# A change to a kernel

A Trainium2 kernel in Tile. Each change is traced through the code before it is run; then its result is given, and at the end why.

## The inputs

From the reference program:

~~~python
D_MODEL = 1024
BATCH = 1
SEQ = 1024
DEPTH = 2
N_EVEN = (DEPTH + 1) // 2
N_ODD = DEPTH // 2
EPS = 1e-6
DA_HEADS = 4
DA_HEAD_DIM = 64
DA_V_DIM = 2 * DA_HEAD_DIM
DA_QK_WIDTH = DA_HEADS * 2 * DA_HEAD_DIM
DA_V_WIDTH = DA_HEADS * DA_V_DIM
ROPE_THETA = 10000.0
Q_BLOCK = 128
SG_GROUPS = 4
SG_CHUNK = 128
SG_GROUP_DIM = 128
SG_WIDTH = SG_GROUPS * SG_GROUP_DIM
AB_IN_WIDTH = 2 * DA_QK_WIDTH + DA_V_WIDTH + 2 * SG_WIDTH
AB_OUT_WIDTH = DA_V_WIDTH + SG_WIDTH
CONV_INNER = D_MODEL
CONV_WIDTH = 31
FFN_HIDDEN = 2816
FFN_CONV_WIDTH = 3
kernel_name = "hybrid_diffattn_sgmlp_conformer_convffn"
_first_inputs = setup_inputs
_narrow_inputs = setup_inputs
~~~

The reference program's inputs, by name, type and shape:

~~~text
x: float32 [1, 1024, 1024]
norm_mix_g: float32 [2, 1024]
norm_ffn_g: float32 [2, 1024]
ab_w_in: float32 [1, 1024, 2560]
ab_w_out: float32 [1, 1024, 1024]
diff_lq1: float32 [1, 64]
diff_lk1: float32 [1, 64]
diff_lq2: float32 [1, 64]
diff_lk2: float32 [1, 64]
diff_subln_g: float32 [1, 128]
sg_ln_g: float32 [1, 512]
sg_ln_b: float32 [1, 512]
sg_w: float32 [1, 4, 128, 128]
sg_b: float32 [1, 4, 128]
conv_w_in: float32 [1, 1024, 2048]
conv_b_in: float32 [1, 2048]
conv_dw_w: float32 [1, 31, 1024]
conv_dw_b: float32 [1, 1024]
conv_ln_g: float32 [1, 1024]
conv_ln_b: float32 [1, 1024]
conv_w_out: float32 [1, 1024, 1024]
conv_b_out: float32 [1, 1024]
ffn_w_up: float32 [2, 1024, 5632]
ffn_dw_w: float32 [2, 3, 5632]
ffn_dw_b: float32 [2, 5632]
ffn_w_down: float32 [2, 2816, 1024]
final_norm_g: float32 [1024]
~~~

## The kernel

This version passes the check below.

~~~python
from contextlib import ExitStack
import numpy as np
import concourse.bass as bass
import concourse.tile as tile
from concourse import mybir
from concourse._compat import with_exitstack
from concourse.masks import make_identity
F32 = mybir.dt.float32
F32R = mybir.dt.float32r
I32 = mybir.dt.int32
BF16 = mybir.dt.bfloat16
AF = mybir.ActivationFunctionType
ALU = mybir.AluOpType
AX = mybir.AxisListType
PSUM = bass.MemoryType.PSUM
DRAM = bass.MemoryType.DRAM
P = 128
S = 1024
D = 1024
NT = S // P
DT = D // P
CH = 512
NCH = S // CH
TPC = CH // P
EPS = 1e-6
HID = 2816
HT = HID // P
CW = 31
PAD = CW - 1
NEG = -1e30
LAMBDA_INIT = 0.2
ROOT_K = 1.0 / (16 * 1.000313 ** 2)
ROOT_MAGIC = float(0x1FBB4F2E)
COL_ENGINES = ((("act", "dve"),) * 2, (("act", "pool"),) * 2)
DOWN_ENGINES = (("act", "pool"), ("act", "pool"))
PH_ENGINES = (("act", "dve"), ("act", "dve"))
POOL_TAPS = 7
WRAW = 4
WHL = 8
ROWS = 5
PRE0, PRE0_LATE = 6, 2
PRE1, PRE1_LATE = 8, 2
DP = HT // 2
DEPTH = 3
S2 = 5
S4 = 3
YB = 12
@with_exitstack
def trunk_kernel(ctx: ExitStack, tc: tile.TileContext, x, norm_mix_g, norm_ffn_g, ab_w_in, ab_w_out,
                 diff_lq1, diff_lk1, diff_lq2, diff_lk2, diff_subln_g, sg_ln_g, sg_ln_b, sg_w, sg_b,
                 conv_w_in, conv_b_in, conv_dw_w, conv_dw_b, conv_ln_g, conv_ln_b, conv_w_out,
                 conv_b_out, ffn_w_up, ffn_dw_w, ffn_dw_b, ffn_w_down, final_norm_g, rope, out):
    nc = tc.nc
    x_in = x[0]
    out_v = out[0]
    const = ctx.enter_context(tc.tile_pool(name="const", bufs=1))
    big = ctx.enter_context(tc.tile_pool(name="big", bufs=2))
    xpool = ctx.enter_context(tc.tile_pool(name="xpool", bufs=2))
    wraw = ctx.enter_context(tc.tile_pool(name="wraw", bufs=WRAW))
    whl = ctx.enter_context(tc.tile_pool(name="whl", bufs=WHL))
    small = ctx.enter_context(tc.tile_pool(name="small", bufs=3))
    wk = ctx.enter_context(tc.tile_pool(name="wk", bufs=1))
    dram = ctx.enter_context(tc.tile_pool(name="dram", bufs=1, space=DRAM))
    ps2 = ctx.enter_context(tc.tile_pool(name="ps2", bufs=1, space=PSUM))
    ps1 = ctx.enter_context(tc.tile_pool(name="ps1", bufs=2, space=PSUM))
    def bank():
        return ps1.tile([P, 512], F32, tag="pm", name="bank", bufs=4)
    def sbank():
        return ps1.tile([P, 512], F32, tag="pa", name="sbank")
    def bank2():
        return ps2.tile([P, 1024], F32, tag="ps2", name="bank2")
    def s2(shape, dt=F32):
        return wk.tile(shape, dt, tag="s2", name="s2", bufs=S2)
    def s4(shape, dt=F32):
        return wk.tile(shape, dt, tag="s4", name="s4", bufs=S4)
    def run(steps):
        for f in steps:
            f()
    def interleave(main, shadow, start=0.0, end=1.0):
        n, k = len(main), 0
        for i, f in enumerate(main):
            f()
            frac = ((i + 1) / n - start) / (end - start)
            while k < len(shadow) and frac > 0 and k < frac * len(shadow):
                shadow[k]()
                k += 1
        run(shadow[k:])
    def spread(steps, n):
        return [g for f in steps for g in [f] + [lambda: None] * (n - 1)]
    ident = const.tile([P, P], F32, name="ident")
    make_identity(nc, ident)
    identr = const.tile([P, P], F32R, name="identr")
    nc.vector.tensor_copy(out=identr, in_=ident)
    def rows_to_cols(dst, loads):
        n = sum(c for _, c in loads)
        st = wk.tile([P, P], F32, tag="rtc", name="rtc", bufs=2)
        r = 0
        for ap, c in loads:
            nc.sync.dma_start(out=st[r:r + c, :], in_=ap)
            r += c
        ps = sbank()
        nc.tensor.transpose(ps[:, :n], st[:n, :], ident[:n, :n])
        nc.vector.tensor_copy(out=dst, in_=ps[:, :n])
    def split_hi_lo(raw, hl_hi, hl_lo, hi_eng="act", lo_eng="pool"):
        if hi_eng == "act":
            nc.scalar.copy(out=hl_hi, in_=raw)
        else:
            nc.vector.tensor_copy(out=hl_hi, in_=raw)
        eng = nc.gpsimd if lo_eng == "pool" else nc.vector
        eng.tensor_sub(out=hl_lo, in0=raw, in1=hl_hi.bitcast(F32))
    def stream(load, engines=(("act", "pool"), ("act", "pool"))):
        raw = wraw.tile([P, 1024], F32, tag="raw", name="raw")
        load(raw)
        halves = []
        for h in range(2):
            hl = whl.tile([P, 2, 512], F32R, tag="whl", name="hl")
            split_hi_lo(raw[:, h * 512:(h + 1) * 512], hl[:, 0, :], hl[:, 1, :], *engines[h])
            halves.append(hl)
        return halves
    PASSES = ((0, 0), (0, 1), (1, 0))
    def load_gain(ap):
        g = wk.tile([P, D], F32, tag="gain", name="gain", bufs=1)
        nc.sync.dma_start(out=g, in_=ap.partition_broadcast(P))
        return g
    def rstd_of(ss, scale, n, tag, out=None):
        v = [small.tile([P, n], F32, tag=f"{tag}v{i}", name="v") for i in range(2)]
        for vi, k in zip(v, (ROOT_K, 0.25)):
            nc.vector.tensor_scalar(out=vi, in0=ss, scalar1=scale * k, scalar2=EPS * k, op0=ALU.mult, op1=ALU.add)
        y = small.tile([P, n], F32, tag=tag + "y", name="y")
        nc.vector.tensor_scalar(out=y.bitcast(I32), in0=v[0].bitcast(I32), scalar1=0.5, scalar2=ROOT_MAGIC,
                                op0=ALU.mult, op1=ALU.add)
        q = small.tile([P, n], F32, tag=tag + "q", name="q")
        for vi in v:
            nc.vector.reciprocal(out=q, in_=y)
            if n <= 2:
                for k in range(n):
                    nc.vector.scalar_tensor_tensor(out=y[:, k:k + 1], in0=q[:, k:k + 1], scalar=vi[:, k:k + 1],
                                                   in1=y[:, k:k + 1], op0=ALU.mult, op1=ALU.add)
            else:
                nc.vector.tensor_mul(out=q, in0=q, in1=vi)
                nc.vector.tensor_add(out=y, in0=y, in1=q)
        out = y if out is None else out
        nc.vector.reciprocal(out=out, in_=y)
        return out
    def rms_tile(xt, gain, junk, out=None, keep=None):
        ss = small.tile([P, 1], F32, tag="ss", name="ss")
        nc.scalar.activation(out=junk, in_=xt.rearrange("p (j c) -> p j c", c=P), func=AF.Square, accum_out=ss)
        r = rstd_of(ss, 1.0 / D, 1, "n", keep)
        if out is None:
            out = wk.tile([P, D], F32, tag="xn", name="xn", bufs=1)
        nc.vector.scalar_tensor_tensor(out=out, in0=xt, scalar=r, in1=gain, op0=ALU.mult, op1=ALU.mult)
        return out
    def new_big():
        return big.tile([P, 2, DT, CH], F32R, tag="big", name="big")
    def tok(t):
        return slice((t % TPC) * P, (t % TPC + 1) * P)
    def transpose_split(src, dst, t, half_bank=None):
        if half_bank:
            for h in range(2):
                ps = half_bank()
                for k in range(4):
                    d = h * 4 + k
                    nc.tensor.transpose(ps[:, k * P:(k + 1) * P], src[:, d * P:(d + 1) * P], ident)
                psv = ps.rearrange("p (j c) -> p j c", c=P)
                hi = dst[:, 0, h * 4:h * 4 + 4, tok(t)]
                nc.scalar.copy(out=hi, in_=psv)
                nc.vector.tensor_sub(out=dst[:, 1, h * 4:h * 4 + 4, tok(t)], in0=psv, in1=hi.bitcast(F32))
            return
        ps = bank2()
        for d in range(DT):
            nc.tensor.transpose(ps[:, d * P:(d + 1) * P], src[:, d * P:(d + 1) * P], ident)
        psv = ps.rearrange("p (j c) -> p j c", c=P)
        hi = dst[:, 0, :, tok(t)]
        nc.scalar.copy(out=hi, in_=psv)
        nc.vector.tensor_sub(out=dst[:, 1, :, tok(t)], in0=psv, in1=hi.bitcast(F32))
    def norm_steps(c, src, gain_ap, dst, in_place=False, hb=None, keep=None, spill=None):
        def f(t):
            xt = src(t)
            if t % TPC == 0:
                dst["gain"] = load_gain(gain_ap)
                dst[c] = new_big()
            junk = dst[c][:, 0, :, tok(t)]
            if spill is not None:
                nc.sync.dma_start(out=spill[t * P:(t + 1) * P, :], in_=xt)
            xn = rms_tile(xt, dst["gain"], junk, xt if in_place else None, None if keep is None else keep[:, t:t + 1])
            transpose_split(xn, dst[c], t, hb)
        return [lambda t=t: f(t) for t in range(c * TPC, (c + 1) * TPC)]
    delayed = []
    def flush():
        while delayed:
            delayed.pop(0)()
    def col_steps(load, hT, c, fin, early=False):
        units = []
        def f(t):
            if t is None or not units:
                units_of()
            if t is None:
                return
            late = [delayed.pop(0)] if len(delayed) >= DEPTH else []
            mm(t, late)
        def units_of():
            for dp in range(DT // 2):
                units.extend(stream(lambda raw: load(raw, dp), COL_ENGINES[dp % 2]))
        def mm(t, late):
            ps = bank()
            n = 0
            for d in range(DT):
                for sa, sw in PASSES:
                    nc.tensor.matmul(ps, lhsT=hT[c][:, sa, d, tok(t)], rhs=units[d][:, sw, :],
                                     start=(n == 0), stop=(n == 3 * DT - 1))
                    n += 1
            run(late)
            after = fin(ps, t)
            if after:
                delayed.append(after)
        steps = [lambda t=t: f(t) for t in range(c * TPC, (c + 1) * TPC)]
        return [lambda: f(None)] + steps if early else steps
    def plain_cols(w, c0):
        def f(raw, dp):
            nc.sync.dma_start(out=raw.rearrange("p (two c) -> p two c", two=2),
                              in_=w[dp * 256:(dp + 1) * 256, c0:c0 + 512].rearrange("(two p) c -> p two c", p=P))
        return f
    def two_cols(w, c0, c1):
        def f(raw, dp):
            rv = raw.rearrange("p (two c) -> p two c", two=2)
            for i, c in enumerate((c0, c1)):
                nc.sync.dma_start(out=rv[:, :, i * 256:(i + 1) * 256],
                                  in_=w[dp * 256:(dp + 1) * 256, c:c + 256].rearrange("(two p) c -> p two c", p=P))
        return f
    def chan_unit(w, ct):
        hl = stream(lambda raw: nc.sync.dma_start(
            out=raw.rearrange("p (d c) -> p d c", c=P),
            in_=w[:, ct * P:(ct + 1) * P].rearrange("(d p) c -> p d c", p=P)))
        return [h.rearrange("p s (d c) -> p s d c", c=P) for h in hl]
    def chan_mm(hv, hT, ps=None):
        ps = bank() if ps is None else ps
        n = 0
        for d in range(DT):
            for sw, sa in PASSES:
                nc.tensor.matmul(ps, lhsT=hv[d // 4][:, sw, d % 4, :], rhs=hT[:, sa, d, :], start=(n == 0), stop=(n == 3 * DT - 1))
                n += 1
        return ps
    xr = {}
    def xtile(t):
        return xr[t // TPC][:, t % TPC, :]
    og = dram.tile([S, D], F32, name="og")
    vd = dram.tile([S, 512], F32, name="vd")
    kd = dram.tile([P, 8, S], F32, name="kd")
    qd = dram.tile([P, 8, 2, S], F32, name="qd")
    xd = [dram.tile([S, D], F32, name=f"xd{l}") for l in range(2)]
    phd = [dram.tile([P, HT, S], F32, name=f"phd{l}") for l in range(2)]
    rn = [const.tile([P, NT], F32, name=f"rn{l}") for l in range(2)]
    M = ExitStack()
    mp = M.enter_context(tc.tile_pool(name="mix", bufs=1))
    hT0 = {}
    def x_load(t):
        xt = mp.tile([P, D], F32, tag="e", name="xt", bufs=3)
        nc.sync.dma_start(out=xt, in_=x_in[t * P:(t + 1) * P, :])
        return xt
    w_in = ab_w_in[0]
    def v_fin(ps, t):
        vt = s2([P, 512])
        nc.scalar.copy(out=vt, in_=ps)
        nc.sync.dma_start(out=vd[t * P:(t + 1) * P, :], in_=vt)
    def v_steps(c, early=False):
        return col_steps(plain_cols(w_in, 1024), hT0, c, v_fin, early)
    ns, vs = norm_steps(0, x_load, norm_mix_g[0], hT0, True, sbank), v_steps(0, True)
    ns[0]()
    vs[0]()
    for i in range(1, TPC):
        ns[i]()
        vs[i]()
    vs[TPC]()
    def qk_fin(hp):
        def f(ps, t):
            psv = ps.rearrange("p (a m c) -> p a m c", a=2, c=64)
            tab = mp.tile([P, 2, 2, 64], F32, tag="tab", name="tab", bufs=1)
            nc.sync.dma_start(out=tab, in_=rope[t * P:(t + 1) * P])
            t1 = s2([P, 2, 4, 64])
            t2 = s2([P, 2, 4, 64])
            nc.vector.tensor_tensor(out=t1, in0=psv, in1=tab[:, 0].unsqueeze(2).to_broadcast([P, 2, 4, 64]), op=ALU.mult)
            for h in range(2):
                o = slice(h * 32, h * 32 + 32)
                i = slice(32 - h * 32, 64 - h * 32)
                nc.vector.tensor_tensor(out=t2[:, :, :, o], in0=psv[:, :, :, i],
                                        in1=tab[:, 1, :, o].unsqueeze(2).to_broadcast([P, 2, 4, 32]), op=ALU.mult)
            nc.vector.tensor_add(out=t1, in0=t1, in1=t2)
            rq = s4([P, 4, 3, 64], F32R)
            rk = s2([P, 4, 2, 64], F32R)
            for r, a in ((rq, 0), (rk, 1)):
                split_hi_lo(t1[:, a], r[:, :, 0, :], r[:, :, 1, :])
            nc.scalar.copy(out=rq[:, :, 2, :], in_=t1[:, 0])
            def second():
                qab = s4([P, 4, 2, P])
                for g in range(2):
                    pq = bank()
                    for i in range(4):
                        m, b = g * 2 + i // 2, i % 2
                        nc.tensor.transpose(pq[:, i * P:(i + 1) * P].bitcast(F32R), rq[:, m, b:b + 2, :], identr)
                    nc.scalar.copy(out=qab[:, g * 2:g * 2 + 2], in_=pq.rearrange("p (m b c) -> p m b c", b=2, c=P))
                pk = bank()
                for m in range(4):
                    nc.tensor.transpose(pk[:, m * P:(m + 1) * P].bitcast(F32R), rk[:, m, :, :], identr)
                kst = s2([P, 4, P])
                nc.vector.tensor_copy(out=kst, in_=pk.rearrange("p (m c) -> p m c", c=P))
                tsl = slice(t * P, (t + 1) * P)
                msl = slice(hp * 4, hp * 4 + 4)
                nc.sync.dma_start(out=kd[:, msl, tsl], in_=kst)
                for b in range(2):
                    nc.sync.dma_start(out=qd[:, msl, b, tsl], in_=qab[:, :, b, :])
            return second
        return f
    def att_steps(c, h):
        st = {}
        nk = (c + 1) * CH
        def load():
            flush()
            qk = xpool.tile([P, 4096], F32R, tag="x16", name="qk")
            st["k"] = qk[:, 0:2048].rearrange("p (m t) -> p m t", m=2)
            st["q"] = qk[:, 2048:4096].rearrange("p (m b t) -> p m b t", m=2, b=2)
            nc.gpsimd.dma_start(out=st["k"][:, :, :nk], in_=kd[:, 2 * h:2 * h + 2, :nk])
            nc.gpsimd.dma_start(out=st["q"], in_=qd[:, 2 * h:2 * h + 2, :, c * CH:(c + 1) * CH])
            st["v"] = []
            for u in range(c + 1):
                vh = mp.tile([P, TPC, P], F32, tag="vh", name="vh", bufs=2)
                nc.sync.dma_start(out=vh, in_=vd[u * CH:(u + 1) * CH, h * P:(h + 1) * P].rearrange("(t p) e -> p t e", p=P))
                st["v"].append(vh)
            st["o"] = mp.tile([P, TPC, P], F32, tag="o4", name="o4", bufs=1)
            st["ss"] = small.tile([P, TPC], F32, tag="ss4", name="ss4")
        def unit(i):
            if i % TPC == 0:
                load()
            kA, q, v = st["k"], st["q"], st["v"]
            j = i % TPC
            L = (i + 1) * P
            nh = 1 if L <= 512 else 2
            n = L // nh
            es = []
            sm = small.tile([P, 2], F32, tag="sm", name="sm")
            nm = small.tile([P, 2], F32, tag="nm", name="nm")
            sc = None
            for m in range(2):
                if nh == 2 or m == 0:
                    sc = bank2()
                for u in range(nh):
                    o0 = (u if nh == 2 else m) * 512
                    o = sc[:, o0:o0 + n]
                    ksl = slice(u * n, (u + 1) * n)
                    nc.tensor.matmul(o, lhsT=q[:, m, 0, tok(i)], rhs=kA[:, m, ksl], start=True, stop=False)
                    if u == nh - 1:
                        nc.tensor.matmul(o[:, n - P:n], lhsT=identb, rhs=maskb, start=False, stop=False)
                    nc.tensor.matmul(o, lhsT=q[:, m, 1, tok(i)], rhs=kA[:, m, ksl], start=False, stop=True)
                scv = sc.rearrange("p (u c) -> p u c", u=2)[:, :, :n]
                if nh == 2:
                    nc.vector.tensor_reduce(out=nm[:, m:m + 1], in_=scv, axis=AX.XY, op=ALU.max, negate=True)
                elif m == 1:
                    nc.vector.tensor_reduce(out=nm, in_=scv, axis=AX.X, op=ALU.max, negate=True)
                if nh == 2 or m == 1:
                    for mm in ((m,) if nh == 2 else (0, 1)):
                        if nh == 2 or mm == 0:
                            et = mp.tile([P, S], F32, tag="e", name="e", bufs=3)
                        e = et if nh == 2 else et[:, mm * 512:(mm + 1) * 512]
                        nc.scalar.activation(out=e[:, :L].rearrange("p (u c) -> p u c", u=nh),
                                             in_=scv if nh == 2 else scv[:, mm:mm + 1, :], func=AF.Exp,
                                             bias=nm[:, mm:mm + 1], accum_out=sm[:, mm:mm + 1])
                        es.append(e)
            rs = small.tile([P, 2], F32, tag="rs", name="rs")
            nc.vector.reciprocal(out=rs, in_=sm)
            cf = small.tile([P, 1], F32, tag="cf", name="cf")
            nc.vector.scalar_tensor_tensor(out=cf, in0=sm[:, 0:1], scalar=nlam, in1=rs[:, 1:2],
                                           op0=ALU.mult, op1=ALU.mult)
            nc.vector.scalar_tensor_tensor(out=es[0][:, :L], in0=es[1][:, :L], scalar=cf, in1=es[0][:, :L],
                                           op0=ALU.mult, op1=ALU.add)
            aT = mp.tile([P, S], F32, tag="aT", name="aT", bufs=1)
            for u in range(0, i + 1, 4):
                w = min(4, i + 1 - u)
                pt = sbank()
                for k in range(w):
                    nc.tensor.transpose(pt[:, k * P:(k + 1) * P], es[0][:, (u + k) * P:(u + k + 1) * P], ident)
                nc.scalar.copy(out=aT[:, u * P:(u + w) * P], in_=pt[:, :w * P])
            po = sbank()
            for kb in range(i + 1):
                nc.tensor.matmul(po[:, :P], lhsT=aT[:, kb * P:(kb + 1) * P], rhs=v[kb // TPC][:, kb % TPC, :],
                                 start=(kb == 0), stop=(kb == i))
            osl = st["o"][:, j, :]
            nc.vector.tensor_scalar_mul(out=osl, in0=po[:, :P], scalar1=rs[:, 0:1])
            nc.scalar.activation(out=po[:, P:2 * P], in_=osl, func=AF.Square, accum_out=st["ss"][:, j:j + 1])
            if j == TPC - 1:
                r = rstd_of(st["ss"], 1.0 / P, TPC, "o")
                for k in range(TPC):
                    nc.vector.scalar_tensor_tensor(out=st["o"][:, k, :], in0=st["o"][:, k, :], scalar=r[:, k:k + 1],
                                                   in1=g08, op0=ALU.mult, op1=ALU.mult)
                nc.sync.dma_start(out=og[c * CH:(c + 1) * CH, h * P:(h + 1) * P].rearrange("(t p) e -> p t e", p=P),
                                  in_=st["o"])
        return [lambda i=i: unit(i) for i in range(c * TPC, (c + 1) * TPC)]
    def gate_fin(j):
        st = {}
        def f(ps, t):
            if t % TPC == 0:
                lngb = mp.tile([P, 2, 256], F32, tag="lngb", name="lngb", bufs=1)
                nc.sync.dma_start(out=lngb[:, 0, :], in_=sg_ln_g[0, j * 256:(j + 1) * 256].partition_broadcast(P))
                nc.sync.dma_start(out=lngb[:, 1, :], in_=sg_ln_b[0, j * 256:(j + 1) * 256].partition_broadcast(P))
                st["gb"] = lngb
            lngb = st["gb"]
            mv = small.tile([P, 2, 2], F32, tag="mv4", name="mv4", bufs=2)
            uz = s2([P, 512])
            nc.scalar.activation(out=uz, in_=ps, func=AF.Gelu_apprx_tanh)
            zn = uz[:, 256:512]
            for g in range(2):
                bs = small.tile([P, 6], F32, tag="bst", name="bst")
                nc.vector.bn_stats(out=bs, in_=zn[:, g * P:(g + 1) * P])
                nc.vector.bn_aggr(out=mv[:, g, :], in_=bs)
            r = rstd_of(mv[:, :, 1], 1.0, 2, "z")
            for g in range(2):
                zg = zn[:, g * P:(g + 1) * P]
                nc.vector.tensor_scalar(out=zg, in0=zg, scalar1=mv[:, g, 0:1], scalar2=r[:, g:g + 1],
                                        op0=ALU.subtract, op1=ALU.mult)
            nc.vector.tensor_mul(out=zn, in0=zn, in1=lngb[:, 0, :])
            nc.vector.tensor_add(out=zn, in0=zn, in1=lngb[:, 1, :])
            def second():
                pz = bank()
                for g in range(2):
                    nc.tensor.matmul(pz[:, g * P:(g + 1) * P], lhsT=sgwT[:, j * 2 + g, :], rhs=zn[:, g * P:(g + 1) * P],
                                     start=True, stop=True)
                gt = s2([P, 256])
                for g in range(2):
                    nc.vector.scalar_tensor_tensor(out=gt[:, g * P:(g + 1) * P], in0=pz[:, g * P:(g + 1) * P],
                                                   scalar=sgbT[:, j * 2 + g:j * 2 + g + 1], in1=uz[:, g * P:(g + 1) * P],
                                                   op0=ALU.add, op1=ALU.mult)
                nc.sync.dma_start(out=og[t * P:(t + 1) * P, 512 + j * 256:512 + (j + 1) * 256], in_=gt)
            return second
        return f
    def qk_steps(c, hp):
        return col_steps(two_cols(w_in, hp * 256, 512 + hp * 256), hT0, c, qk_fin(hp))
    def gate_steps(c, j):
        return col_steps(two_cols(w_in, 1536 + j * 256, 2048 + j * 256), hT0, c, gate_fin(j))
    ogT = {}
    def og_steps(c):
        def f(t):
            if t % TPC == 0:
                ogT[c] = new_big()
            ot = mp.tile([P, D], F32, tag="e", name="ot", bufs=3)
            nc.sync.dma_start(out=ot, in_=og[t * P:(t + 1) * P, :])
            transpose_split(ot, ogT[c], t)
        return [lambda t=t: f(t) for t in range(c * TPC, (c + 1) * TPC)]
    def out_steps(w, actT, c, prepare, after=None):
        def fin(half):
            def f(ps, t):
                if half == 0 and t % TPC == 0:
                    prepare(c)
                xt = xtile(t)[:, half * 512:(half + 1) * 512]
                nc.vector.tensor_add(out=xt, in0=ps, in1=xt)
                if after:
                    after(xt, half)
            return f
        return [f for half in range(2) for f in col_steps(plain_cols(w, half * 512), actT, c, fin(half))]
    dws, halos = [], []
    def head_steps(l, c, hT, js):
        dw, halo, w_up = dws[l], halos[l], ffn_w_up[l]
        def up(ct):
            ps = chan_mm(chan_unit(w_up, ct), hT[c])
            y = s2([P, CH])
            nc.scalar.activation(out=y, in_=ps, func=AF.Identity, scale=dw[:, 2, ct:ct + 1], bias=dw[:, 3, ct:ct + 1])
            for k in range(2):
                sh = 2 - k
                nc.vector.scalar_tensor_tensor(out=y[:, sh:], in0=ps[:, :CH - sh], scalar=dw[:, k, ct:ct + 1],
                                               in1=y[:, sh:], op0=ALU.mult, op1=ALU.add)
                if c > 0:
                    nc.vector.scalar_tensor_tensor(out=y[:, :sh], in0=halo[:, ct, k:2], scalar=dw[:, k, ct:ct + 1],
                                                   in1=y[:, :sh], op0=ALU.mult, op1=ALU.add)
            if c < NCH - 1:
                nc.vector.tensor_copy(out=halo[:, ct, :], in_=ps[:, CH - 2:])
            return y
        cur = {}
        def up_g(j):
            cur["g"] = yg = up(HT + j)
            nc.scalar.activation(out=yg, in_=yg, func=AF.Silu)
        def up_a(j):
            ya = up(j)
            nc.vector.tensor_tensor(out=ya, in0=ya, in1=cur["g"], op=ALU.mult)
            nc.sync.dma_start(out=phd[l][:, j, c * CH:(c + 1) * CH], in_=ya)
        return [f for j in js for f in (lambda j=j: up_g(j), lambda j=j: up_a(j))]
    def combos(l, hT, up_pool):
        T = {}
        def f(k):
            if k == 0:
                T["gain"] = load_gain(norm_ffn_g[l])
                T["row"] = []
                T[1], T[2] = (xpool.tile([P, 2, 4, CH], F32R, tag="x16", name="t12") for _ in range(2))
                T[3] = up_pool.tile([P, 2, 4, CH], F32R, name="t3")
            xs = []
            for c in range(2):
                t = c * TPC + k
                xt = up_pool.tile([P, D], F32, tag="row", name="xa", bufs=ROWS)
                nc.sync.dma_start(out=xt, in_=xd[l][t * P:(t + 1) * P, :])
                nc.vector.scalar_tensor_tensor(out=xt, in0=xt, scalar=rn[l][:, t:t + 1], in1=T["gain"],
                                               op0=ALU.mult, op1=ALU.mult)
                xs.append(xt)
            xa, xb = xs
            nc.vector.tensor_sub(out=xa[:, :512], in0=xb[:, :512], in1=xa[:, :512])
            nc.gpsimd.tensor_sub(out=xb[:, :512], in0=xb[:, 512:], in1=xb[:, :512])
            nc.vector.tensor_sub(out=xb[:, 512:], in0=xb[:, 512:], in1=xa[:, :512])
            nc.gpsimd.tensor_sub(out=xa[:, 512:], in0=xa[:, 512:], in1=xb[:, 512:])
            for i, src in ((1, xa[:, :512]), (3, xb[:, :512]), (2, xb[:, 512:])):
                turn(src, T[i][:, 0, :, tok(k)], T[i][:, 1, :, tok(k)])
            T["row"].append(xa)
        def turn(src, hi, lo):
            ps = sbank()
            for d in range(4):
                nc.tensor.transpose(ps[:, d * P:(d + 1) * P], src[:, d * P:(d + 1) * P], ident)
            psv = ps.rearrange("p (j c) -> p j c", c=P)
            nc.scalar.copy(out=hi, in_=psv)
            nc.vector.tensor_sub(out=lo, in0=psv, in1=hi.bitcast(F32))
        def last(k):
            turn(T["row"][k][:, 512:], hT[1][:, 0, 0:4, tok(k)], hT[1][:, 1, 0:4, tok(k)])
        return [lambda k=k: f(k) for k in range(TPC)], [lambda k=k: last(k) for k in range(TPC)], T
    def pair_steps(l, hT, T, js, up_pool):
        dw, w_up = dws[l], ffn_w_up[l]
        B = {1: lambda sa, d: hT[0][:, sa, d, :], 2: lambda sa, d: hT[0][:, sa, 4 + d, :],
             3: lambda sa, d: hT[1][:, sa, 4 + d, :], 4: lambda sa, d: hT[1][:, sa, d, :]}
        for n, i in ((5, 1), (6, 2), (7, 3)):
            B[n] = lambda sa, d, i=i: T[i][:, sa, d, :]
        def row():
            r = up_pool.tile([P, S + 2], F32, tag="row", name="row", bufs=ROWS)
            nc.gpsimd.memset(r[:, :2], 0.0)
            return r
        def part(raw, lo_eng):
            hl = whl.tile([P, 2, 512], F32R, tag="whl", name="hl")
            split_hi_lo(raw, hl[:, 0, :], hl[:, 1, :], lo_eng=lo_eng)
            return hl.rearrange("p s (d c) -> p s d c", c=P)
        def product(ps, n, hv, start, stop):
            i = 0
            for d in range(4):
                for sw, sa in PASSES:
                    nc.tensor.matmul(ps, lhsT=hv[:, sw, d, :], rhs=B[n](sa, d), start=(start and i == 0),
                                     stop=(i == 11), skip_group_check=True)
                    i += 1
        def conv(r, ct):
            y = s4([P, S])
            nc.scalar.activation(out=y, in_=r[:, 2:], func=AF.Identity, scale=dw[:, 2, ct:ct + 1], bias=dw[:, 3, ct:ct + 1])
            for k in (1, 0):
                nc.vector.scalar_tensor_tensor(out=y, in0=r[:, k:k + S], scalar=dw[:, k, ct:ct + 1], in1=y,
                                               op0=ALU.mult, op1=ALU.add)
            return y
        def f(j):
            g, v = (wraw.tile([P, 1024], F32, tag="raw", name="raw") for _ in range(2))
            for raw, ct in ((g, HT + j), (v, j)):
                nc.sync.dma_start(out=raw.rearrange("p (d c) -> p d c", c=P),
                                  in_=w_up[:, ct * P:(ct + 1) * P].rearrange("(d p) c -> p d c", p=P))
            g1, g2, v1, v2 = g[:, :512], g[:, 512:], v[:, :512], v[:, 512:]
            s = s2([P, 512])
            a1 = part(g1, "pool")
            nc.vector.tensor_add(out=s, in0=v1, in1=v2)
            a5 = part(s, "dve")
            nc.vector.tensor_sub(out=v1, in0=g1, in1=v1)
            nc.vector.tensor_sub(out=s, in0=s, in1=g1)
            a6 = part(s, "dve")
            nc.gpsimd.tensor_sub(out=s, in0=g2, in1=s)
            a3 = part(s, "pool")
            a7 = part(v1, "pool")
            a2 = part(g2, "pool")
            a4 = part(v2, "pool")
            rg, rv_ = row(), row()
            A, C = bank(), bank()
            product(A, 1, a1, True, False)
            p1 = s2([P, CH])
            nc.scalar.copy(out=p1, in_=A)
            product(C, 5, a5, True, False)
            p5 = s2([P, CH])
            nc.scalar.copy(out=p5, in_=C)
            product(A, 6, a6, False, False)
            u2 = s2([P, CH])
            nc.scalar.copy(out=u2, in_=A)
            product(C, 3, a3, False, True)
            nc.vector.tensor_add(out=rg[:, 2 + CH:], in0=C, in1=u2)
            product(A, 7, a7, False, False)
            nc.vector.tensor_add(out=rv_[:, 2 + CH:], in0=A, in1=p5)
            Bk = bank()
            product(Bk, 2, a2, True, True)
            nc.vector.tensor_add(out=rg[:, 2:2 + CH], in0=Bk, in1=p1)
            yg = conv(rg, HT + j)
            nc.scalar.activation(out=yg, in_=yg, func=AF.Silu)
            product(A, 4, a4, False, True)
            nc.scalar.copy(out=rv_[:, 2:2 + CH], in_=A)
            yv = conv(rv_, j)
            nc.vector.tensor_tensor(out=yv, in0=yv, in1=yg, op=ALU.mult)
            nc.sync.dma_start(out=phd[l][:, j, :], in_=yv)
        return [lambda j=j: f(j) for j in js]
    def down_steps(l, c):
        w_dn = ffn_w_down[l]
        st = {}
        def f(half, dp):
            if dp == 0:
                st["ps"] = [bank() for _ in range(TPC)]
            wd = stream(lambda raw: plain_cols(w_dn, half * 512)(raw, dp), DOWN_ENGINES)
            ph = stream(lambda raw: nc.sync.dma_start(out=raw.rearrange("p (two c) -> p two c", two=2),
                                                      in_=phd[l][:, 2 * dp:2 * dp + 2, c * CH:(c + 1) * CH]), PH_ENGINES)
            if dp == DP - 2:
                st["held"] = (wd, ph)
                return
            held = [(wd, ph)]
            if dp == DP - 1:
                held.insert(0, st["held"])
            for k in range(TPC):
                n, ps = 0, st["ps"][k]
                for wds, phs in held:
                    for i in range(2):
                        for sa, sw in PASSES:
                            nc.tensor.matmul(ps, lhsT=phs[i][:, sa, k * P:(k + 1) * P], rhs=wds[i][:, sw, :],
                                             start=(dp == 0 and n == 0), stop=(dp == DP - 1 and n == 11))
                            n += 1
                if dp == DP - 1:
                    xt = xtile(c * TPC + k)[:, half * 512:(half + 1) * 512]
                    nc.vector.tensor_add(out=xt, in0=ps, in1=xt)
        return [lambda half=half, dp=dp: f(half, dp) for half in range(2) for dp in range(DP)]
    def x_from(src):
        def f(c):
            xr[c] = xpool.tile([P, TPC, D], F32, tag="x16", name="xr")
            nc.sync.dma_start(out=xr[c], in_=src[c * CH:(c + 1) * CH, :].rearrange("(t p) d -> p t d", p=P))
        return f
    maskb = mp.tile([P, P], BF16, name="maskb")
    identb = mp.tile([P, P], BF16, name="identb")
    nc.vector.tensor_copy(out=identb, in_=ident)
    mf = wk.tile([P, P], F32, tag="rtc", name="rtc", bufs=2)
    nc.gpsimd.memset(mf, 0.0)
    nc.gpsimd.affine_select(out=mf, in_=mf, compare_op=ALU.is_ge, fill=NEG, base=0,
                            pattern=[[-1, P]], channel_multiplier=1)
    nc.vector.tensor_copy(out=maskb, in_=mf)
    lv = s2([P, 4, 64])
    for i, ap in enumerate((diff_lq1, diff_lk1, diff_lq2, diff_lk2)):
        nc.sync.dma_start(out=lv[:, i, :], in_=ap[0].partition_broadcast(P))
    lp = s2([P, 2, 64])
    lvv = lv.rearrange("p (a b) c -> p a b c", b=2)
    nc.vector.tensor_tensor(out=lp, in0=lvv[:, :, 0, :], in1=lvv[:, :, 1, :], op=ALU.mult)
    ls = mp.tile([P, 2], F32, name="ls")
    nc.vector.reduce_sum(out=ls, in_=lp, axis=AX.X)
    nc.scalar.activation(out=ls, in_=ls, func=AF.Exp)
    nlam = mp.tile([P, 1], F32, name="nlam")
    nc.vector.tensor_sub(out=nlam, in0=ls[:, 1:2], in1=ls[:, 0:1])
    nc.vector.tensor_scalar_add(out=nlam, in0=nlam, scalar1=-LAMBDA_INIT)
    g08 = mp.tile([P, P], F32, name="g08")
    nc.sync.dma_start(out=g08, in_=diff_subln_g[0].partition_broadcast(P))
    nc.vector.tensor_scalar_mul(out=g08, in0=g08, scalar1=1.0 - LAMBDA_INIT)
    sgwT = mp.tile([P, 4, P], F32, name="sgwT")
    sgbT = mp.tile([P, 4], F32, name="sgbT")
    rows_to_cols(sgbT, [(sg_b[0], 4)])
    for g in range(4):
        st = wk.tile([P, P], F32, tag="rtc", name="rtc", bufs=2)
        nc.sync.dma_start(out=st, in_=sg_w[0, g])
        nc.gpsimd.affine_select(out=st, in_=st, compare_op=ALU.is_ge, fill=0.0, base=0,
                                pattern=[[-1, P]], channel_multiplier=1)
        ps = sbank()
        nc.tensor.transpose(ps[:, :P], st, ident)
        nc.vector.tensor_copy(out=sgwT[:, g, :], in_=ps[:, :P])
    cw = const.tile([P, DT, CW], F32, name="cw")
    cb = const.tile([P, 40], F32, name="cb")
    yhalo = const.tile([P, DT, PAD], F32, name="yhalo")
    nc.gpsimd.memset(yhalo, 0.0)
    for l in range(2):
        dws.append(const.tile([P, 4, 2 * HT], F32, name=f"dw{l}"))
        halos.append(const.tile([P, 2 * HT, 2], F32, name=f"halo{l}"))
    def const_steps():
        rv = lambda ap: ap.rearrange("(c p) -> c p", p=P)
        def taps(c):
            st = wk.tile([CW, P], F32, tag="rtc", name="rtc", bufs=2)
            nc.sync.dma_start(out=st, in_=conv_dw_w[0, :, c * P:(c + 1) * P])
            ps = sbank()
            nc.tensor.transpose(ps[:, :CW], st, ident[:CW, :CW])
            nc.vector.tensor_copy(out=cw[:, c, :], in_=ps[:, :CW])
        steps = [lambda l=l, k=k: rows_to_cols(dws[l][:, k, :], [(rv(ffn_dw_w[l, k] if k < 3 else ffn_dw_b[l]), 2 * HT)])
                 for l in range(2) for k in range(4)]
        steps += [lambda c=c: taps(c) for c in range(DT)]
        return steps + [lambda: rows_to_cols(cb, [(rv(conv_b_in[0]), 16), (rv(conv_dw_b[0]), 8), (rv(conv_ln_g[0]), 8),
                                                  (rv(conv_ln_b[0]), 8)])]
    run(qk_steps(0, 0))
    run(gate_steps(0, 0))
    interleave([f for pair in zip(gate_steps(0, 1), norm_steps(1, x_load, norm_mix_g[0], hT0, True, sbank)) for f in pair],
               const_steps())
    interleave(qk_steps(0, 1) + v_steps(1) + qk_steps(1, 0), [f for h in range(4) for f in att_steps(0, h)] + og_steps(0))
    run(qk_steps(1, 1))
    hF0 = {}
    interleave(out_steps(ab_w_out[0], ogT, 0, x_from(x_in)) +
               norm_steps(0, xtile, norm_ffn_g[0], hF0, hb=sbank, keep=rn[0], spill=xd[0]) +
               gate_steps(1, 0) + gate_steps(1, 1) + head_steps(0, 0, hF0, range(PRE0 - PRE0_LATE)),
               [f for h in range(4) for f in att_steps(1, h)] + [flush] + og_steps(1), 0.0, 0.9)
    run(out_steps(ab_w_out[0], ogT, 1, x_from(x_in)))
    interleave(head_steps(0, 0, hF0, range(PRE0 - PRE0_LATE, PRE0)),
               norm_steps(1, xtile, norm_ffn_g[0], hF0, keep=rn[0], spill=xd[0]), 0.0, 0.3)
    M.close()
    def ffn_rest(l, hT, pre):
        with tc.tile_pool(name=f"up{l}", bufs=1) as up_pool:
            first, last, T = combos(l, hT, up_pool)
            interleave(head_steps(l, 1, hT, range(pre)), first, 0.0, 0.6)
            run(last)
            run(pair_steps(l, hT, T, range(pre, HT), up_pool))
    ffn_rest(0, hF0, PRE0)
    C = ExitStack()
    cp = C.enter_context(tc.tile_pool(name="conv", bufs=1))
    def conv_in_steps(c, hT, ys, wide=False):
        def f(ct):
            wa = chan_unit(conv_w_in[0], ct)
            wg = chan_unit(conv_w_in[0], DT + ct)
            y = cp.tile([P, PAD + CH], F32, tag="yb", name="yb", bufs=YB)
            nc.vector.tensor_copy(out=y[:, :PAD], in_=yhalo[:, ct, :])
            two = bank2() if wide else None
            pa = chan_mm(wa, hT[c], two[:, :512] if wide else None)
            pg = chan_mm(wg, hT[c], two[:, 512:] if wide else None)
            sg = s2([P, CH])
            nc.scalar.activation(out=sg, in_=pg, func=AF.Sigmoid, bias=cb[:, 8 + ct:9 + ct])
            nc.vector.scalar_tensor_tensor(out=y[:, PAD:], in0=pa, scalar=cb[:, ct:ct + 1], in1=sg,
                                           op0=ALU.add, op1=ALU.mult)
            if c < NCH - 1:
                nc.vector.tensor_copy(out=yhalo[:, ct, :], in_=y[:, CH:])
            ys.append(y)
        return [lambda ct=ct: f(ct) for ct in range(DT)]
    def dw_steps(ys):
        st = {}
        def begin(ct):
            y = ys[ct]
            st["acc"] = acc = sbank()
            nc.scalar.activation(out=acc, in_=y[:, PAD:], func=AF.Identity, scale=cw[:, ct, PAD:PAD + 1],
                                 bias=cb[:, 16 + ct:17 + ct])
            st["ap"] = ap = cp.tile([P, CH], F32, tag="ap", name="ap", bufs=1)
            nc.scalar.activation(out=ap, in_=y[:, 0:CH], func=AF.Copy, scale=cw[:, ct, 0:1])
        def pool_tap(ct, k):
            pr = cp.tile([P, CH], F32, tag="pr", name="pr", bufs=2)
            nc.scalar.activation(out=pr, in_=ys[ct][:, k:k + CH], func=AF.Copy, scale=cw[:, ct, k:k + 1])
            nc.gpsimd.tensor_add(out=st["ap"], in0=st["ap"], in1=pr)
        def dve_tap(ct, k):
            nc.vector.scalar_tensor_tensor(out=st["acc"], in0=ys[ct][:, k:k + CH], scalar=cw[:, ct, k:k + 1],
                                           in1=st["acc"], op0=ALU.mult, op1=ALU.add)
        def end(ct):
            nc.vector.tensor_tensor(out=ys[ct][:, PAD:], in0=st["acc"], in1=st["ap"], op=ALU.add)
        steps = []
        for ct in range(DT):
            steps.append(lambda ct=ct: begin(ct))
            ptaps = list(range(1, 1 + POOL_TAPS))
            dtaps = list(range(1 + POOL_TAPS, PAD))
            while dtaps or ptaps:
                if ptaps:
                    steps.append(lambda ct=ct, k=ptaps.pop(0): pool_tap(ct, k))
                for _ in range(4):
                    if dtaps:
                        steps.append(lambda ct=ct, k=dtaps.pop(0): dve_tap(ct, k))
            steps.append(lambda ct=ct: end(ct))
        return steps
    def ln_steps(c, ys, acT):
        def f(t):
            if t % TPC == 0:
                acT[c] = new_big()
            ps = bank2()
            bs = small.tile([P, 2, 6], F32, tag="cst2", name="cst2")
            for ct in range(DT):
                nc.tensor.transpose(ps[:, ct * P:(ct + 1) * P], ys[ct][:, PAD + (t % TPC) * P:PAD + (t % TPC + 1) * P], ident)
            for half in range(2):
                nc.vector.bn_stats(out=bs[:, half, :], in_=ps[:, half * 512:(half + 1) * 512])
            mv = small.tile([P, 2], F32, tag="mv", name="mv")
            nc.vector.bn_aggr(out=mv, in_=bs)
            r = rstd_of(mv[:, 1:2], 1.0, 1, "c")
            nb = small.tile([P, 1], F32, tag="nb", name="nb")
            nc.vector.scalar_tensor_tensor(out=nb, in0=mv[:, 0:1], scalar=-1.0, in1=r, op0=ALU.mult, op1=ALU.mult)
            yn = cp.tile([P, D], F32, tag="yn", name="yn", bufs=1)
            nc.scalar.activation(out=yn, in_=ps, func=AF.Identity, scale=r, bias=nb)
            for half in range(2):
                pt = sbank()
                sl = cp.tile([P, 512], F32, tag="sl", name="sl", bufs=1)
                for k in range(4):
                    ct = half * 4 + k
                    nc.tensor.transpose(pt[:, k * P:(k + 1) * P], yn[:, ct * P:(ct + 1) * P], ident)
                for k in range(4):
                    ct = half * 4 + k
                    nc.scalar.activation(out=sl[:, k * P:(k + 1) * P], in_=pt[:, k * P:(k + 1) * P], func=AF.Silu,
                                         scale=cb[:, 24 + ct:25 + ct], bias=cb[:, 32 + ct:33 + ct])
                hs = slice(half * 4, half * 4 + 4)
                split_hi_lo(sl.rearrange("p (c k) -> p c k", k=P), acT[c][:, 0, hs, tok(t)], acT[c][:, 1, hs, tok(t)],
                            lo_eng="dve")
        return [lambda t=t: f(t) for t in range(c * TPC, (c + 1) * TPC)]
    def out_bias(c):
        st = {}
        def f(xt, half):
            if half not in st:
                st[half] = s2([P, 512])
                nc.sync.dma_start(out=st[half], in_=conv_b_out[0, half * 512:(half + 1) * 512].partition_broadcast(P))
            nc.gpsimd.tensor_add(out=xt, in0=xt, in1=st[half])
        return f
    hC, hF1, acT = {}, {}, {}
    ys = [[], []]
    for c in range(NCH):
        x_from(xd[0])(c)
    run(down_steps(0, 0))
    d1 = down_steps(0, 1)
    interleave(d1[:4], norm_steps(0, xtile, norm_mix_g[1], hC, hb=sbank), 0.0, 1.0)
    d1, ci = d1[4:], conv_in_steps(0, hC, ys[0], True)
    run([ci[0], d1[0], ci[1], d1[1]])
    interleave([f for pair in zip(ci[2:], d1[2:8]) for f in pair] + d1[8:], dw_steps(ys[0]), 0.0, 1.0)
    ci = conv_in_steps(1, hC, ys[1])
    run([f for pair in zip(norm_steps(1, xtile, norm_mix_g[1], hC, hb=sbank), ln_steps(0, ys[0], acT)) for f in pair])
    run(ci[:4])
    dws1 = dw_steps(ys[1])
    interleave(out_steps(conv_w_out[0], acT, 0, lambda c: None, out_bias(0)) + ci[4:], dws1[:len(dws1) // 2], 0.0, 1.0)
    interleave(norm_steps(0, xtile, norm_ffn_g[1], hF1, keep=rn[1], spill=xd[1]) +
               head_steps(1, 0, hF1, range(PRE1 - PRE1_LATE)),
               dws1[len(dws1) // 2:] + spread(ln_steps(1, ys[1], acT), 16), 0.0, 0.9)
    run(out_steps(conv_w_out[0], acT, 1, lambda c: None, out_bias(1)))
    interleave(head_steps(1, 0, hF1, range(PRE1 - PRE1_LATE, PRE1)),
               norm_steps(1, xtile, norm_ffn_g[1], hF1, keep=rn[1], spill=xd[1]), 0.0, 0.3)
    C.close()
    ffn_rest(1, hF1, PRE1)
    for c in range(NCH):
        x_from(xd[1])(c)
    def final_steps(c):
        st = {}
        def f(t):
            if t % TPC == 0:
                st["g"] = load_gain(final_norm_g)
            xt = xtile(t)
            junk = wk.tile([P, D], F32, tag="xn", name="xn", bufs=1)
            ss = small.tile([P, 2], F32, tag="sm", name="ss2")
            for h in range(2):
                hs = slice(h * 512, (h + 1) * 512)
                nc.scalar.activation(out=junk[:, hs], in_=xt[:, hs], func=AF.Square, accum_out=ss[:, h:h + 1])
            nc.vector.tensor_add(out=ss[:, 0:1], in0=ss[:, 0:1], in1=ss[:, 1:2])
            halves = [slice(h * 512, (h + 1) * 512) for h in range(2)]
            g = st["g"]
            late = c * TPC + TPC - t
            for h, hs in enumerate(halves):
                if late > 1 or h == 1:
                    eng = nc.vector if late == 1 or (late == 2 and h == 1) else nc.gpsimd
                    eng.tensor_mul(out=xt[:, hs], in0=xt[:, hs], in1=g[:, hs])
            r = rstd_of(ss[:, 0:1], 1.0 / D, 1, "n")
            for h, hs in enumerate(halves):
                if late > 1 or h == 1:
                    nc.scalar.activation(out=xt[:, hs], in_=xt[:, hs], func=AF.Copy, scale=r)
                else:
                    nc.vector.scalar_tensor_tensor(out=xt[:, hs], in0=xt[:, hs], scalar=r, in1=g[:, hs],
                                                   op0=ALU.mult, op1=ALU.mult)
                nc.sync.dma_start(out=out_v[t * P:(t + 1) * P, hs], in_=xt[:, hs])
        return [lambda t=t: f(t) for t in range(c * TPC, (c + 1) * TPC)]
    run(down_steps(1, 0))
    interleave(down_steps(1, 1), final_steps(0), 0.0, 0.5)
    run(final_steps(1))
_INS = ["x", "norm_mix_g", "norm_ffn_g", "ab_w_in", "ab_w_out", "diff_lq1", "diff_lk1", "diff_lq2", "diff_lk2",
        "diff_subln_g", "sg_ln_g", "sg_ln_b", "sg_w", "sg_b", "conv_w_in", "conv_b_in", "conv_dw_w", "conv_dw_b",
        "conv_ln_g", "conv_ln_b", "conv_w_out", "conv_b_out", "ffn_w_up", "ffn_dw_w", "ffn_dw_b", "ffn_w_down",
        "final_norm_g"]
def rope_tables():
    f = np.float32
    inv = (f(1.0) / (f(10000.0) ** (np.arange(0, 64, 2, dtype=f) / f(64)))).astype(f)
    ang = (np.arange(S, dtype=f)[:, None] * inv[None, :]).astype(f)
    c, s = np.cos(ang).astype(f), np.sin(ang).astype(f)
    cs = np.stack([np.concatenate([c, c], -1), np.concatenate([-s, s], -1)], 1)
    return np.ascontiguousarray(np.stack([cs * f(0.125), cs], 2)).astype(f)
def kernel(**inputs):
    import concourse.bacc as bacc
    from concourse.bass_utils import run_bass_kernel_spmd
    nc = bacc.Bacc("TRN2", target_bir_lowering=False, num_devices=1, dynamic_dma_scratch_size=2048)
    arrays, args = {}, []
    for name in _INS:
        a = np.ascontiguousarray(inputs[name])
        arrays[f"in_{name}"] = a
        args.append(nc.dram_tensor(f"in_{name}", a.shape, mybir.dt.from_np(a.dtype), kind="ExternalInput").ap())
    tab = rope_tables()
    arrays["rope_tab"] = tab
    args.append(nc.dram_tensor("rope_tab", tab.shape, F32, kind="ExternalInput").ap())
    args.append(nc.dram_tensor("out_0", (1, S, D), F32, kind="ExternalOutput").ap())
    with tile.TileContext(nc, schedule_with_timeline_sim=True) as tc:
        trunk_kernel(tc, *args)
    r = run_bass_kernel_spmd(nc, [arrays], core_ids=[0])
    return r.results[0]["out_0"]
~~~

## The check

Each version is built for the chip and then run in the instruction-level simulator with its race detector on. The run must end, and the outputs must be finite and agree with the reference within bounds. A version can fail by a data race, a semaphore race, a deadlock, NaN or inf, wrong values, a read of memory that it has not written, or a refusal by the build. The simulator fills memory that was never written with NaN and refuses most reads of bytes that still belong to an earlier tile. Tile gives a tile its slot at its first write; tiles of one tag take their slots in the order in which the code first writes them, while other ready work may be reordered; a deadlock over slots is found when the kernel is built. The race detector takes semaphore waits and drains, with what follows from them, as order. Queue order serves between TensorE's matmuls and transposes, except in the row-tile case below; on another engine it does not order a compute instruction's write after an earlier compute instruction's read, whatever the distance. It also counts as data races, when nothing orders them, two engines on one PSUM bank and 32-partition quadrant, reads included; two matmuls from different row tiles of one tiling mode into one bank and quadrant; and two Pool instructions in which different Q7 cores both read or both write the same 16 partitions, the cores being counted from each operand's start partition. A wait on an engine's compute instruction covers its earlier compute instructions. Most reads of SBUF or PSUM bytes last written under another tensor's name are refused, padding included.

## Change 1, to the kernel above

~~~diff
--- before.py
+++ after.py
@@ -61,14 +61,21 @@
     small = ctx.enter_context(tc.tile_pool(name="small", bufs=3))
     wk = ctx.enter_context(tc.tile_pool(name="wk", bufs=1))
     dram = ctx.enter_context(tc.tile_pool(name="dram", bufs=1, space=DRAM))
-    ps2 = ctx.enter_context(tc.tile_pool(name="ps2", bufs=1, space=PSUM))
-    ps1 = ctx.enter_context(tc.tile_pool(name="ps1", bufs=2, space=PSUM))
+    psp = {}
+    def open_psum(wide):
+        if psp:
+            psp["ctx"].close()
+        psp["ctx"] = ExitStack()
+        for name, n in (("ps2", wide), ("pa", 2), ("pm", 6 - 2 * wide)):
+            psp[name] = psp["ctx"].enter_context(tc.tile_pool(name=f"{name}{wide}", bufs=n, space=PSUM))
+    open_psum(2)
+    ctx.callback(lambda: psp["ctx"].close())
     def bank():
-        return ps1.tile([P, 512], F32, tag="pm", name="bank", bufs=4)
+        return psp["pm"].tile([P, 512], F32, tag="pm", name="bank")
     def sbank():
-        return ps1.tile([P, 512], F32, tag="pa", name="sbank")
+        return psp["pa"].tile([P, 512], F32, tag="pa", name="sbank")
     def bank2():
-        return ps2.tile([P, 1024], F32, tag="ps2", name="bank2")
+        return psp["ps2"].tile([P, 1024], F32, tag="ps2", name="bank2")
     def s2(shape, dt=F32):
         return wk.tile(shape, dt, tag="s2", name="s2", bufs=S2)
     def s4(shape, dt=F32):
@@ -676,8 +683,8 @@
     run(gate_steps(0, 0))
     interleave([f for pair in zip(gate_steps(0, 1), norm_steps(1, x_load, norm_mix_g[0], hT0, True, sbank)) for f in pair],
                const_steps())
-    interleave(qk_steps(0, 1) + v_steps(1) + qk_steps(1, 0), [f for h in range(4) for f in att_steps(0, h)] + og_steps(0))
-    run(qk_steps(1, 1))
+    interleave(qk_steps(0, 1) + v_steps(1) + qk_steps(1, 0),
+               [f for h in range(4) for f in att_steps(0, h)] + og_steps(0)); run(qk_steps(1, 1))
     hF0 = {}
     interleave(out_steps(ab_w_out[0], ogT, 0, x_from(x_in)) +
                norm_steps(0, xtile, norm_ffn_g[0], hF0, hb=sbank, keep=rn[0], spill=xd[0]) +
@@ -687,6 +694,7 @@
     interleave(head_steps(0, 0, hF0, range(PRE0 - PRE0_LATE, PRE0)),
                norm_steps(1, xtile, norm_ffn_g[0], hF0, keep=rn[0], spill=xd[0]), 0.0, 0.3)
     M.close()
+    open_psum(1)
     def ffn_rest(l, hT, pre):
         with tc.tile_pool(name=f"up{l}", bufs=1) as up_pool:
             first, last, T = combos(l, hT, up_pool)
~~~

### Trace

1. The diff, in order.
 - Hunk 1a: pools `ps2` (bufs 1) and `ps1` (bufs 2, with "pm" at 4) are replaced by `open_psum(wide)`, which opens three PSUM pools with `wide`, 2 and `6 - 2 * wide` buffers. `open_psum(2)` is called at once, and a callback on `ctx` closes the last set.
 - Hunk 1b: `bank()`, `sbank()` and `bank2()` look the pool up in `psp` and drop `bufs=4`. The shapes are unchanged: 512, 512 and 1024 fp32.
 - Hunk 2: two statements are laid out differently, with `run(qk_steps(1, 1))` after a semicolon.
 - Hunk 3: `open_psum(1)` comes after `M.close()`, before `ffn_rest`.

2. PSUM space. The Trainium skill's PSUM page gives 8 banks of 2 KiB per partition. With wide=2, `bank2` takes 2 × 2 = 4, "pa" 2 and "pm" 6 - 4 = 2, in all 8. With wide=1, the sum is 2 + 2 + 4 = 8. Both sets fit, and the second equals the old layout. No refusal for space.

3. Pool lifetimes. Is a pool closed beneath a newer one? At `open_psum(1)`, `mix` is already closed by `M.close()`, and the PSUM pools are the last still open. `up0`, `conv` and `up1` open and close afterwards. At the end the callback runs first on `ctx`, since it was registered last. The nesting is clean.

4. Closures over the switch. Does a delayed function use a bank of a closed pool? The `second` closures of `gate_steps(1, ...)` are the only candidates. They are popped by later column steps, by `load()`'s `flush()`, or by the `[flush]` step before `og_steps(1)`. They also call `bank()` when run, so the lookup is current. No held PSUM tile crosses `M.close()`. This closes.

5. Hunk 2. The order of calls is the same: the interleave, then `qk_steps(1, 1)`. No effect.

6. Users of two "pm" slots before `open_psum(1)`. `head_steps` takes one bank in each `up`. `v_steps` takes one for each t, and `v_fin` empties it with a scalar copy into an s2 tile. `gate_fin`'s `second` takes one `pz` beside the live `ps`, which makes two. `down_steps` with four and `pair_steps` with three run only after the switch, where "pm" has 4. `out_steps` too takes one for each t, and its own `tensor_add` empties it. What remains is `qk_fin`.

7. Trips of `run(qk_steps(0, 0))`, t = 0..3. Nothing is pending at the start, because `v_fin` returns None.
 - t=0: `ps` is filled; fin writes t1, t2 and rk (s2) and rq0 (s4); `second0` is appended, length 1.
 - t=1: likewise, rq1, length 2. t=2: likewise, rq2, length 3.
 - t=3: `late = [delayed.pop(0)] if len(delayed) >= DEPTH else []` with DEPTH = 3 pops `second0`.
 Each rq is read by transposes only inside its own `second`, so rq0, rq1 and rq2 are all live at t=3. They fill the three s4 slots (`S4 = 3`). rk0, rk1 and rk2 hold three of the five s2 slots.

8. Order of first writes at t=3. In `mm`, `ps = bank()` is filled by 24 matmuls, then `run(late)`, then `fin(ps, t)`. The "pm" order is therefore ps3, pq(g=0), pq(g=1), pk. The s4 order is qab0, then rq3. The s2 order is kst0, then t1 and t2 of t=3, then rk3.

9. Can pq(g=1) get a slot? "pm" now has two: ps3 holds one and pq(g=0) the other. One of those must be released first.
 - Releasing pq(g=0) needs its reader `nc.scalar.copy(out=qab[:, g * 2:g * 2 + 2], in_=pq...)`. That copy is the first write of qab0, so it needs an s4 slot. The three are held by rq0, rq1 and rq2. rq1 and rq2 wait for later `second` calls. rq0 is released only after its last reader, the g=1 transposes of `rq[:, m, b:b + 2, :]` with m = 2, 3. Those write pq(g=1), the very tile that waits.
 - Releasing ps3 needs fin's reads, `nc.vector.tensor_tensor(out=t1, in0=psv, ...)` and the t2 pair. These are first writes of s2 tiles that come after kst0 in the code, and tiles of one tag are first written in code order. kst0 is written from pk, and pk takes its "pm" slot after pq(g=1).
 Both paths come back to pq(g=1).

10. Can reordering break the cycle? ps3 is before pq(g=0) in the same tag, so it cannot give way. Earlier banks do not help: ps0 to ps2 were read by their own fins and are already counted as free. t1 and t2 of t=2 were freed after `nc.scalar.copy(out=rq[:, :, 2, :], in_=t1[:, 0])` and the splits, so s2 has two free slots; what stops t1 of t=3 is its place behind kst0, not space. No other s4 tile exists yet: `conv` in `pair_steps`, the other user, comes much later.

11. Why did the old count work? With 4 banks, ps3, pq(g=0), pq(g=1) and pk all fit. Both transpose groups run before the qab copy, rq0 is released, qab0 takes its slot, kst0 follows, and then fin reads ps3. The count of four is exactly what this step needs, so the old constant agrees with the chain.

12. Remaining places. `bank2()` with two buffers before the switch only adds room: attention scores and `transpose_split` need one at a time. `sbank` keeps 2. Bank conflicts do not arise from the split, since each tile still fills whole banks.

13. Weighing. Space, pool nesting and the reordered text all close. The cycle at t=3 of the first `qk_steps` rests on fixed counts: two "pm" slots, three s4 slots all holding rq, and s2 first writes in code order. No schedule avoids it. It would be found as a slot deadlock when the kernel is built, before any value or race could be observed.

Verdict before the run: it deadlocks (chance of passing: 4 in 100).

### Result

The version deadlocked.

~~~text
DeadlockException: Deadlock detected!
Tile lngb_1052 (needed by I-1053, InstDMACopy from kernel.py::408) is waiting for a slot of tag 'lngb' (without tag= or offset=, a tile's tag is its name) of pool 'mix' (bufs=1); all of that tag's slots are held by lngb_745.
Tile vh_2130 (needed by I-2131, InstDMACopy from kernel.py::333) is waiting for a slot of tag 'vh' (without tag= or offset=, a tile's tag is its name) of pool 'mix' (bufs=2); all of that tag's slots are held by vh_1597, vh_1865.
Tile tab_1542 (needed by I-1543, InstDMACopy from kernel.py::285) is waiting for a slot of tag 'tab' (without tag= or offset=, a tile's tag is its name) of pool 'mix' (bufs=1); all of that tag's slots are held by tab_646.
Tile bank_630 (needed by I-631, InstMatmult from kernel.py::306) is waiting for a slot of tag 'pm' of pool 'pm2' (bufs=2); all of that tag's slots are held by bank_598, bank_624.
Tile s4_623 (needed by I-629, InstTensorCopy from kernel.py::307) is waiting for a slot of tag 's4' (without tag= or offset=, a tile's tag is its name) of pool 'wk' (bufs=3); all of that tag's slots are held by s4_511, s4_551, s4_591.
Tile hl_987 (needed by I-988, InstTensorCopy from kernel.py::113) is waiting for a slot of tag 'whl' of pool 'whl' (bufs=8); all of that tag's slots are held by hl_664, hl_667, hl_673, hl_676, hl_682, hl_685, hl_691, hl_694.
Tile raw_1474 (needed by I-1475, InstDMACopy from kernel.py::234) is waiting for a slot of tag 'raw' (without tag= or offset=, a tile's tag is its name) of pool 'wraw' (bufs=4); all of that tag's slots are held by raw_1002, raw_1011, raw_984, raw_993.
Tile gain_5605 (needed by I-5606, InstDMACopy from kernel.py::130) is waiting for a slot of tag 'gain' (without tag= or offset=, a tile's tag is its name) of pool 'wk' (bufs=1); all of that tag's slots are held by gain_3754.
If the tiles on a line above must be live at the same time, raise bufs= for their tag or give some of them another tag.
[cut]
~~~

## Trying a fix

Step 9 found this cycle: bank_630 is pq(g=1), blocked by ps3 (bank_598) and pq(g=0) (bank_624); qab0 (s4_623) is blocked by rq0, rq1 and rq2 (s4_511, s4_551, s4_591). A repair must leave qab0 one s4 slot; DEPTH 2 does so without more SBUF.

~~~diff
--- before.py
+++ after.py
@@ -42,5 +42,5 @@
 PRE1, PRE1_LATE = 8, 2
 DP = HT // 2
-DEPTH = 3
+DEPTH = 2
 S2 = 5
 S4 = 3
~~~

With two closures pending, rq0 and rq1 leave the third s4 slot to qab0. Its copies free pq(g=0), then pq(g=1); pk and kst0 follow, and fin can read its own bank. Gate closures need only pz beside ps, and at most two uz stay pending in s2. Both PSUM layouts remain at 8 banks and SBUF does not grow. The remaining risk is a second fault at the pool switch, which no run has reached yet. Chance of passing: 89 in 100.

The patched version passed the check.

The run confirms that the patch cures the build-time deadlock and that the pool switch builds; the patched version was not run on a chip. "A repair must leave qab0 one s4 slot" is false: taking `kst` out of tag s2 would let `t1` and `t2` free `ps`. The patch keeps the change whole, but q/k and gate closures wait one column step less.

## Why change 1 failed

With "pm" at two slots, `ps` and `pq` for g=0 hold both. Emptying that `pq` needs an s4 slot for `qab`, and the three `rq` tiles hold all of them; the oldest is freed only by the transposes into `pq` for g=1. The other way out, freeing `ps`, is closed by the rule that tiles of one tag are first written in code order, which comes from the stated check. `kst` and `t1` share tag s2, so the reads that free `ps` stand behind `pk`, although s2 has room. Before the change, `bufs=4` on tag "pm" protected these lines, because `ps`, both `pq` tiles and `pk` fitted together.

On a chip. The build stops while the instructions are being ordered, so no program exists and nothing reaches a chip.

The trace in hindsight. The trace's forecast was right. Step 9 decided it: both releases lead back to `pq` for g=1, though the s2 half of the cycle is not in the printed part of the message. Step 11 is false in "The count of four is exactly what this step needs". Three suffice: `ps`, `pq` g=0 and `pq` g=1 let all transposes of `rq` run, the oldest `rq` is freed, `qab` is written, and the emptied g=0 bank serves `pk` (a three-slot build is not run). The pool sums of 8 banks and the count of three `rq` tiles recount correctly. The result settles that reordering does not break the cycle at `DEPTH = 3`. The patched version passes with "pm" still at 2 before the switch, so two slots are enough once one s4 slot is free for `qab`.

To carry over. When a change cuts a PSUM tag's slots, find the step with the most banks open at once and follow what frees each. If the freeing read first writes a tile of a shared tag, check which earlier tile of that tag must be written before it, and whether that tag has a free slot.
